# A change to a kernel

A Trainium2 kernel in Tile. Each change is traced through the code before it is run; then its result is given, and at the end why.

## The reference

~~~python
import jax, jax.numpy as jnp
from jax import lax
import numpy as np
D_MODEL = 1024
BATCH = 1
SEQ = 1024
DEPTH = 2
FOX_HEADS = 8
FOX_HEAD_DIM = 64
FOX_WIDTH = FOX_HEADS * FOX_HEAD_DIM
RET_HEADS = 4
RET_HEAD_DIM = 128
RET_WIDTH = RET_HEADS * RET_HEAD_DIM
MIX_WIDTH = FOX_WIDTH + RET_WIDTH
IN_COLS = 3 * FOX_WIDTH + FOX_HEADS + 4 * RET_WIDTH
D_FF = 4 * D_MODEL
Q_BLOCK = 128
RET_CHUNK = 128
ROPE_BASE = 10000.0
LN_EPS = 1e-5
GN_EPS = 1e-5
DEEPNORM_ALPHA = (2 * DEPTH) ** 0.25
DEEPNORM_BETA = (8 * DEPTH) ** -0.25
kernel_name = "fox_retention_hybrid_deepnorm"
SPLITS = [FOX_WIDTH, 2 * FOX_WIDTH, 3 * FOX_WIDTH, 3 * FOX_WIDTH + FOX_HEADS,
          3 * FOX_WIDTH + FOX_HEADS + RET_WIDTH, 3 * FOX_WIDTH + FOX_HEADS + 2 * RET_WIDTH,
          3 * FOX_WIDTH + FOX_HEADS + 3 * RET_WIDTH]
def layernorm(x, g, b):
    xf = x.astype(jnp.float32)
    mu = jnp.mean(xf, axis=-1, keepdims=True)
    var = jnp.mean(jnp.square(xf - mu), axis=-1, keepdims=True)
    y = (xf - mu) * lax.rsqrt(var + LN_EPS)
    return (y * g + b).astype(x.dtype)
def rotary(x):
    s, d = x.shape[1], x.shape[-1]
    half = d // 2
    inv_freq = ROPE_BASE ** (-jnp.arange(half, dtype=jnp.float32) / half)
    ang = jnp.arange(s, dtype=jnp.float32)[:, None] * inv_freq[None, :]
    cos = jnp.cos(ang)[None, :, None, :]
    sin = jnp.sin(ang)[None, :, None, :]
    x1, x2 = x[..., :half].astype(jnp.float32), x[..., half:].astype(jnp.float32)
    return jnp.concatenate([x1 * cos - x2 * sin, x1 * sin + x2 * cos], axis=-1).astype(x.dtype)
def fox_attention(q, k, v, log_f):
    b, s, h, d = q.shape
    n_blocks = s // Q_BLOCK
    scale = d ** -0.5
    c = jnp.cumsum(log_f.astype(jnp.float32), axis=1).transpose(0, 2, 1)
    qb = q.reshape(b, n_blocks, Q_BLOCK, h, d).transpose(1, 0, 2, 3, 4)
    cb = c.reshape(b, h, n_blocks, Q_BLOCK).transpose(2, 0, 1, 3)
    key_pos = jnp.arange(s)
    def block(args):
        i, q_i, c_i = args
        scores = jnp.einsum('bqhd,bkhd->bhqk', q_i, k).astype(jnp.float32) * scale
        bias = c_i[..., :, None] - c[..., None, :]
        q_pos = i * Q_BLOCK + jnp.arange(Q_BLOCK)
        causal = key_pos[None, :] <= q_pos[:, None]
        logits = jnp.where(causal, scores + bias, -jnp.inf)
        p = jax.nn.softmax(logits, axis=-1)
        return jnp.einsum('bhqk,bkhd->bqhd', p.astype(v.dtype), v)
    out = lax.map(block, (jnp.arange(n_blocks), qb, cb))
    return out.transpose(1, 0, 2, 3, 4).reshape(b, s, h * d)
def retention_chunkwise(q, k, v, gamma):
    b, s, h, dk = q.shape
    dv = v.shape[-1]
    n_chunks = s // RET_CHUNK
    log_g = jnp.log(gamma)
    idx = jnp.arange(RET_CHUNK, dtype=jnp.float32)
    diff = idx[:, None] - idx[None, :]
    decay_mask = jnp.where(diff >= 0,
                           jnp.exp(log_g[:, None, None] * jnp.maximum(diff, 0.0)), 0.0)
    xi = jnp.exp(log_g[:, None] * (idx + 1.0))[..., None]
    zeta = jnp.exp(log_g[:, None] * (RET_CHUNK - 1.0 - idx))[..., None]
    chunk_decay = jnp.exp(log_g * RET_CHUNK)[:, None, None]
    def to_chunks(t):
        return t.reshape(b, n_chunks, RET_CHUNK, h, t.shape[-1]).transpose(1, 0, 3, 2, 4)
    def step(state, inp):
        q_i, k_i, v_i = inp
        inner = jnp.einsum('bhqd,bhkd->bhqk', q_i, k_i) * decay_mask
        o = (jnp.einsum('bhqk,bhkv->bhqv', inner, v_i)
             + jnp.einsum('bhqd,bhdv->bhqv', q_i * xi, state))
        state = chunk_decay * state + jnp.einsum('bhkd,bhkv->bhdv', k_i * zeta, v_i)
        return state, o
    state0 = jnp.zeros((b, h, dk, dv), jnp.float32)
    _, out = lax.scan(step, state0, (to_chunks(q), to_chunks(k), to_chunks(v)))
    return out.transpose(1, 0, 3, 2, 4).reshape(b, s, h, dv)
def head_groupnorm(x, g):
    xf = x.astype(jnp.float32)
    mu = jnp.mean(xf, axis=-1, keepdims=True)
    var = jnp.mean(jnp.square(xf - mu), axis=-1, keepdims=True)
    return ((xf - mu) * lax.rsqrt(var + GN_EPS) * g).astype(x.dtype)
def hybrid_layer(x, w_in, w_out, w_ff1, w_ff2, ln1_g, ln1_b, ln2_g, ln2_b, b_forget, ret_gn_g, gamma):
    b, s, _ = x.shape
    proj = jnp.einsum('bsd,dc->bsc', x, w_in)
    fq, fk, fv, f_logit, rq, rk, rv, rg = jnp.split(proj, SPLITS, axis=-1)
    fshape = (b, s, FOX_HEADS, FOX_HEAD_DIM)
    log_f = jax.nn.log_sigmoid((f_logit + b_forget).astype(jnp.float32))
    fox_out = fox_attention(fq.reshape(fshape), fk.reshape(fshape), fv.reshape(fshape), log_f)
    rshape = (b, s, RET_HEADS, RET_HEAD_DIM)
    q_r = rotary(rq.reshape(rshape))
    k_r = rotary(rk.reshape(rshape)) * (RET_HEAD_DIM ** -0.5)
    ret = retention_chunkwise(q_r, k_r, rv.reshape(rshape), gamma)
    ret = head_groupnorm(ret, ret_gn_g).reshape(b, s, RET_WIDTH).astype(x.dtype)
    ret_out = jax.nn.silu(rg) * ret
    mixed = jnp.concatenate([fox_out.astype(x.dtype), ret_out], axis=-1)
    mix = jnp.einsum('bsc,cd->bsd', mixed, w_out)
    x = layernorm(DEEPNORM_ALPHA * x + mix, ln1_g, ln1_b)
    hid = jnp.square(jax.nn.relu(jnp.einsum('bsd,df->bsf', x, w_ff1)))
    ff = jnp.einsum('bsf,fd->bsd', hid, w_ff2)
    return layernorm(DEEPNORM_ALPHA * x + ff, ln2_g, ln2_b)
def setup_inputs(seed: int = 0) -> dict:
    key = jax.random.key(seed)
    ks = jax.random.split(key, 12)
    f32 = jnp.float32
    x = jax.random.normal(ks[0], (BATCH, SEQ, D_MODEL), f32)
    w_in = jax.random.normal(ks[1], (DEPTH, D_MODEL, IN_COLS), f32) * D_MODEL ** -0.5
    col = jnp.arange(IN_COLS)
    is_value = (((col >= SPLITS[1]) & (col < SPLITS[2]))
                | ((col >= SPLITS[5]) & (col < SPLITS[6])))
    w_in = w_in * jnp.where(is_value, DEEPNORM_BETA, 1.0).astype(f32)
    w_out = jax.random.normal(ks[2], (DEPTH, MIX_WIDTH, D_MODEL), f32) * (MIX_WIDTH ** -0.5 * DEEPNORM_BETA)
    w_ff1 = jax.random.normal(ks[3], (DEPTH, D_MODEL, D_FF), f32) * (D_MODEL ** -0.5 * DEEPNORM_BETA)
    w_ff2 = jax.random.normal(ks[4], (DEPTH, D_FF, D_MODEL), f32) * (D_FF ** -0.5 * DEEPNORM_BETA)
    ln1_g = 1.0 + 0.02 * jax.random.normal(ks[5], (DEPTH, D_MODEL), f32)
    ln1_b = 0.02 * jax.random.normal(ks[6], (DEPTH, D_MODEL), f32)
    ln2_g = 1.0 + 0.02 * jax.random.normal(ks[7], (DEPTH, D_MODEL), f32)
    ln2_b = 0.02 * jax.random.normal(ks[8], (DEPTH, D_MODEL), f32)
    b_forget = jax.random.uniform(ks[9], (DEPTH, FOX_HEADS), f32, 1.0, 5.0)
    ret_gn_g = 1.0 + 0.02 * jax.random.normal(ks[10], (DEPTH, RET_HEADS, RET_HEAD_DIM), f32)
    return {"x": x, "w_in": w_in, "w_out": w_out, "w_ff1": w_ff1, "w_ff2": w_ff2,
            "ln1_g": ln1_g, "ln1_b": ln1_b, "ln2_g": ln2_g, "ln2_b": ln2_b,
            "b_forget": b_forget, "ret_gn_g": ret_gn_g}
def reference(x, w_in, w_out, w_ff1, w_ff2, ln1_g, ln1_b, ln2_g, ln2_b, b_forget, ret_gn_g):
    gamma = 1.0 - jnp.exp2(-5.0 - jnp.arange(RET_HEADS, dtype=jnp.float32))
    for layer in range(DEPTH):
        x = hybrid_layer(x, w_in[layer], w_out[layer], w_ff1[layer], w_ff2[layer],
                         ln1_g[layer], ln1_b[layer], ln2_g[layer], ln2_b[layer],
                         b_forget[layer], ret_gn_g[layer], gamma)
    return x
_drawn_inputs = setup_inputs
def setup_inputs(seed=0):
    import zlib
    import numpy as np
    out = dict(_drawn_inputs(seed))
    spreads = {}
    factors = {'ret_gn_g': 8.0}
    for name, (base, spread) in spreads.items():
        noise = np.random.default_rng([zlib.crc32(name.encode()), seed]).standard_normal(out[name].shape)
        drawn = base * np.exp(spread * noise) if base else spread * noise
        out[name] = __import__('jax').numpy.asarray(drawn.astype(out[name].dtype))
    for name, factor in factors.items():
        out[name] = (out[name] * factor).astype(out[name].dtype)
    return out
~~~

## The kernel

This version passes the check below. Parts that the changes do not touch are left out, as marked.

~~~python
from contextlib import ExitStack
import numpy as np
import concourse.bass as bass
import concourse.tile as tile
from concourse import mybir
from concourse._compat import with_exitstack
F32 = mybir.dt.float32
F32R = mybir.dt.float32r
BF16 = mybir.dt.bfloat16
AF = mybir.ActivationFunctionType
ALU = mybir.AluOpType
PSUM = bass.MemoryType.PSUM
DRAM = bass.MemoryType.DRAM
P = 128
S = 1024
D = 1024
L = 2
FH, FD = 8, 64
RH, RD = 4, 128
NT = S // P
C_FQ, C_FK, C_FV = 0, 512, 1024
C_RQ, C_RK, C_RV, C_RG = 1544, 2056, 2568, 3080
ALPHA = (2 * L) ** 0.25
EPS = 1e-5
# ... lines 25 to 34 stand in the diff
    ang = np.arange(S, dtype=np.float32)[:, None] * inv.astype(np.float32)[None, :]
    rope = np.stack([np.cos(ang), np.sin(ang)], axis=1).astype(np.float32)
    eye = np.eye(P, dtype=np.float32)
    j, i = np.meshgrid(np.arange(P), np.arange(P), indexing="ij")
# ... lines 39 to 49 left out
def hybrid_trunk(ctx: ExitStack, tc, x, w_in, w_out, w_ff1, w_ff2, ln1_g, ln1_b, ln2_g, ln2_b,
                 b_forget, ret_gn_g, cst_d, rope_d, out):
    nc = tc.nc
    A, V, G, PE, SP = nc.scalar, nc.vector, nc.gpsimd, nc.tensor, nc.sync
    cp = ctx.enter_context(tc.tile_pool(name="cp", bufs=1))
    act = ctx.enter_context(tc.tile_pool(name="act", bufs=ACT_SLOTS))
    wp = ctx.enter_context(tc.tile_pool(name="wp", bufs=RING))
    dp = ctx.enter_context(tc.tile_pool(name="dp", bufs=1, space=DRAM))
    ps_mm = ctx.enter_context(tc.tile_pool(name="psmm", bufs=2, space=PSUM))
    ps_qk = ctx.enter_context(tc.tile_pool(name="psqk", bufs=2, space=PSUM))
    ps_tr = ctx.enter_context(tc.tile_pool(name="pstr", bufs=2, space=PSUM))
    ps_pv = ctx.enter_context(tc.tile_pool(name="pspv", bufs=2, space=PSUM))
    cst = cp.tile([P, 576], F32, tag="cst", name="cst")
    SP.dma_start(cst, cst_d)
    ident = cst[:, 0:128]
    keep2 = cst[:, 128:384]
    gq = cst[:, 512:544]
    gk = cst[:, 544:576]
    ibf = cp.tile([P, P], BF16, tag="ibf", name="ibf")
    V.tensor_copy(ibf, ident)
    mbf = cp.tile([P, P], BF16, tag="mbf", name="mbf")
# ... lines 71 to 77 stand in the diff
    v_d = dp.tile([S, FH, 2, FD], F32R, tag="v_d", name="v_d")
    c_d = dp.tile([FH, S], F32, tag="c_d", name="c_d")
    r_d = dp.tile([S, RH * RD], F32, tag="r_d", name="r_d")
    x_d = dp.tile([S, D], F32, tag="x_d", name="x_d")
    uid = [0]
    def nm(s):
        uid[0] += 1
        return f"{s}_{uid[0]}"
    rot = [0]
    def bank():
        rot[0] += 1
# ... lines 89 to 94 stand in the diff
            V.tensor_tensor(lo, src, hi.bitcast(F32), op=ALU.subtract)
        else:
            A.mul(hi, src, scale)
            V.scalar_tensor_tensor(lo, src, scale, hi.bitcast(F32), op0=ALU.mult, op1=ALU.subtract)
    specs, order = {}, []
    def spec(key, ap):
        specs[key] = ap
        order.append(key)
    for l in range(L):
        wi = w_in[l].rearrange("(k p) c -> p k c", p=P)
        wo = w_out[l].rearrange("(k p) c -> p k c", p=P)
        w1 = w_ff1[l].rearrange("(k p) c -> p k c", p=P)
# ... lines 107 to 111 left out
        for r in range(2):
            for name, c0 in (("rq", C_RQ), ("rk", C_RK), ("rg", C_RG), ("rv", C_RV)):
                block((name, r), c0 + 256 * r, 256)
        for p in range(FH // 2):
            for name, c0 in (("fq", C_FQ), ("fk", C_FK)):
                spec((l, name, p), wi[:, :, c0 + 128 * p : c0 + 128 * p + 128])
# ... lines 118 to 130 stand in the diff
        key = order[emitted[0]]
        emitted[0] += 1
        src = specs[key]
        _, kk, cc = src.shape
        st = wp.tile([P, kk, cc], F32, tag="wst", name=nm("wst"), bufs=2)
        SP.dma_start(st, src)
        hi = wp.tile([P, kk, cc], F32R, tag="whi", name=nm("whi"))
        lo = wp.tile([P, kk, cc], F32R, tag="wlo", name=nm("wlo"))
        split(hi, lo, st)
        loaded[key] = (hi, lo)
    def weight(*key):
        while emitted[0] < min(len(order), place[key] + 1 + AHEAD):
            load_next()
        return loaded.pop(key)
    def mm3(ps, lhs, rhs, ks, first=True, last=True):
        n = len(ks)
        for i, k in enumerate(ks):
            for j, (a, b) in enumerate(((1, 0), (0, 1), (0, 0))):
                PE.matmul(ps, lhs(a, k), rhs(b, k), start=first and i == 0 and j == 0,
                          stop=last and i == n - 1 and j == 2)
# ... lines 151 to 154 left out
        def tile(self, part, g, h):
            key = (part, g, h)
            if key not in self.t:
                self.t[key] = self.pool.tile([P, 4, 512], F32R, tag=self.tag, name=nm(self.tag))
            return self.t[key]
        def at(self, part, k, t0, n):
            t = self.t[(part, k // 4, t0 // 512)]
            return t[:, k % 4, t0 % 512 : t0 % 512 + n]
    def transpose_in(dst, src, tt, groups=2):
        for g in range(groups):
            tr = ps_tr.tile([P, 4, P], F32, tag="tr", name=nm("tr"))
            for j in range(4):
                PE.transpose(tr[:, j, :], src[:, (4 * g + j) * P : (4 * g + j + 1) * P], ident)
            o = (tt % 4) * P
            split(dst.tile(0, g, tt // 4)[:, :, o : o + P], dst.tile(1, g, tt // 4)[:, :, o : o + P], tr)
    def rstd_of(pool, mv, n):
        sd = pool.tile([P, n], F32, tag="sd", name=nm("sd"), bufs=2)
        G.tensor_scalar(sd, mv[:, :, 1], EPS, 1.0, op0=ALU.add, op1=ALU.mult)
        rs = pool.tile([P, n], F32, tag="rs", name=nm("rs"), bufs=2)
        G.tensor_tensor(rs, sd, half[:, 0:n], op=ALU.pow)
# ... lines 175 to 191 stand in the diff
            src = ps.rearrange("p (t h d) -> p t h d", t=nt, h=4)
            split(vt[:, :, :, 0, :], vt[:, :, :, 1, :], src)
            dst = v_d[t0 * P : (t0 + nt) * P, h0 : h0 + 4, :, :]
# ... lines 195 to 205 stand in the diff
        z = pool.tile([P, NT, FH], F32, tag="z", name=nm("z"), bufs=1)
        for tt in range(NT):
            ps = bank()
            mm3(ps[:, 0:264], lambda a, k: xT.at(a, k, tt * P, P), lambda b, k: wv[k // 4][b][:, k % 4, :], range(8))
            store(ps[:, 0:256], tt, 1, 4)
            V.tensor_tensor(z[:, tt, :], ps[:, 256:264], bf, op=ALU.add)
        return z
    def forget_sums(z, pool):
# ... lines 214 to 217 left out
        na, e, u, d, ru, ln, sp = (t(s) for s in ("f_na", "f_e", "f_u", "f_d", "f_ru", "f_ln", "f_sp"))
        V.scalar_tensor_tensor(na, zf, -1.0, zf, op0=ALU.mult, op1=ALU.min)
        A.activation(e, na, AF.Exp)
        V.tensor_scalar(u, e, 1.0, None, op0=ALU.add)
        V.scalar_tensor_tensor(d, u, -1.0, e, op0=ALU.add, op1=ALU.subtract)
        V.reciprocal(ru, u)
        A.activation(ln, u, AF.Ln)
        V.tensor_tensor(d, d, ru, op=ALU.mult)
# ... lines 226 to 239 stand in the diff
            for tp in range(NT // 2):
                ps = bank()
                for j in range(2):
# ... lines 243 to 250 stand in the diff
                rb = pool.tile([P, 2, 2, 2, 64], F32, tag="rb", name=nm("rb"), bufs=2)
                for j in range(2):
                    tt = 2 * tp + j
                    for h in range(2):
                        sc = gt[:, tt * RH + 2 * r + h : tt * RH + 2 * r + h + 1]
                        for o, tab in ((ra, cos), (rb, sin)):
                            V.scalar_tensor_tensor(o[:, j, h], p4[:, j, h], sc,
                                                   tab[:, tt, :].unsqueeze(1).broadcast_to([P, 2, 64]),
                                                   op0=ALU.mult, op1=ALU.mult)
                nat = pool.tile([P, 2, 2, 2, 64], F32, tag="n" + name, name=nm("n" + name), bufs=4 if natural is not None else 2)
                for j in range(2):
                    G.tensor_tensor(nat[:, j, :, 0, :], ra[:, j, :, 0, :], rb[:, j, :, 1, :], op=ALU.subtract)
# ... lines 263 to 275 stand in the diff
        kT = rotate("rk", gk, kn)
        gates = []
        for tp, ps in project("rg"):
            gt = pool.tile([P, 2, 256], F32, tag="gt", name=nm("gt"), bufs=4)
            A.activation(gt.rearrange("p a b -> p (a b)"), ps, AF.Silu)
# ... lines 281 to 327 stand in the diff
                ps = ps_mm.tile([P, 512], F32, tag="mm", name=nm("mm"))
# ... lines 329 to 339 stand in the diff
            t = pool.tile([P, RH * RD], F32, tag="rl", name=nm("rl"), bufs=1)
# ... lines 341 to 350 stand in the diff
            for part in range(2):
                kt = pool.tile([P, S], F32R, tag=f"ks{part}", name=nm("ks"), bufs=2)
# ... lines 353 to 421 stand in the diff
            cos = pool.tile([P, NT, 64], F32, tag="cos", name=nm("cos"))
# ... lines 423 to 443 stand in the diff
            for e in range(2):
# ... lines 445 to 467 stand in the diff
            if c < 4:
                return mix[c][:, part, t0 : t0 + n]
            return mr.at(part, c - 4, t0, n)
        with tc.tile_pool(name=f"p3_{l}", bufs=1) as pool:
            acc = []
            for tp in range(NT // 2):
                if tp == 0:
                    a = pool.tile([P, 2, D], F32, tag="acc", name=nm("acc"))
# ... lines 476 to 480 left out
            lg = pool.tile([P, D], F32, tag="lg", name=nm("lg"))
            lb = pool.tile([P, D], F32, tag="lb", name=nm("lb"))
# ... lines 483 to 488 left out
                        x1T.t[(part, g, hf)] = pool.tile([P, 4, 512], F32R, tag="x1T", name=nm("x1T"), bufs=8)
            stats = pool.tile([P, NT, 2, 6], F32, tag="stats", name=nm("stats"))
            for dq in range(4):
                w = {g: weight(l, "wo", dq, g) for g in (1, 0)}
                for tp in range(NT // 2):
# ... lines 494 to 498 left out
                    V.scalar_tensor_tensor(zz, zz, ALPHA, ps.rearrange("p (j n) -> p j n", j=2), op0=ALU.mult, op1=ALU.add)
                    if dq % 2 == 1:
                        for j in range(2):
                            V.bn_stats(stats[:, 2 * tp + j, dq // 2, :], acc[tp][:, j, 512 * (dq // 2) : 512 * (dq // 2) + 512])
                    if dq == 3:
# ... lines 504 to 555 stand in the diff
        layer(l, xT, nxt)
        xT = nxt
_INS = ['x', 'w_in', 'w_out', 'w_ff1', 'w_ff2', 'ln1_g', 'ln1_b', 'ln2_g', 'ln2_b', 'b_forget', 'ret_gn_g']
def kernel(**inputs):
# ... lines 560 to 563 left out
    def put(name, a):
        arrays[name] = a
        args.append(nc.dram_tensor(name, a.shape, mybir.dt.from_np(a.dtype), kind="ExternalInput").ap())
# ... lines 567 to 572 left out
    args.append(nc.dram_tensor("out_0_dram", (S, D), F32, kind="ExternalOutput").ap())
# ... lines 574 to 577 left out
~~~

## The check

Each version is built for the chip and then run in the instruction-level simulator with its race detector on. The run must end, and the outputs must be finite and agree with the reference within bounds. A version can fail by a data race, a semaphore race, a deadlock, NaN or inf, wrong values, a read of memory that it has not written, or a refusal by the build. The simulator fills memory that was never written with NaN and refuses most reads of bytes that still belong to an earlier tile. Tile gives a tile its slot at its first write; tiles of one tag take their slots in the order in which the code first writes them, while other ready work may be reordered; a deadlock over slots is found when the kernel is built. The race detector takes semaphore waits and drains, with what follows from them, as order. Queue order serves between TensorE's matmuls and transposes, except in the row-tile case below; on another engine it does not order a compute instruction's write after an earlier compute instruction's read, whatever the distance. It also counts as data races, when nothing orders them, two engines on one PSUM bank and 32-partition quadrant, reads included; two matmuls from different row tiles of one tiling mode into one bank and quadrant; and two Pool instructions in which different Q7 cores both read or both write the same 16 partitions, the cores being counted from each operand's start partition. A wait on an engine's compute instruction covers its earlier compute instructions. Most reads of SBUF or PSUM bytes last written under another tensor's name are refused, padding included.

## Change 1, to the kernel above

~~~diff
--- before.py
+++ after.py
@@ -25,10 +25,16 @@
 NEG = -1.0e30
 BIG = 3.0e38
 NM = 32
-CH = 2
+CHUNKS = [[2 * c, 2 * c + 1] for c in range(14)] + [[28, 29, 30, 31]]
+CUT_FROM = 5
 ACT_SLOTS = 11
 RING = 4
 AHEAD = 2
+SC_BUFS = 4
+PT_BUFS = 3
+DEPTH = 1
+LAG = 2
+FILL = (16, 16, 16, 16, 16, 16, 8, 8)
 def _consts():
     half = RD // 2
     inv = np.float32(10000.0) ** (-np.arange(half, dtype=np.float32) / np.float32(half))
@@ -71,7 +77,7 @@
     V.tensor_copy(mbf, cst[:, 384:512])
     half = cp.tile([P, 2], F32, tag="half", name="half")
     V.memset(half, -0.5)
-    ones = cp.tile([FH, S], F32, tag="ones", name="ones")
+    ones = cp.tile([FH, 512], F32, tag="ones", name="ones")
     V.memset(ones, 1.0)
     q_d = dp.tile([FH, 2, FD, S], F32R, tag="q_d", name="q_d")
     k_d = dp.tile([FH, 2, FD, S], F32R, tag="k_d", name="k_d")
@@ -89,6 +95,22 @@
         if rot[0] % 2:
             return ps_mm.tile([P, 512], F32, tag="mm", name=nm("mm"))
         return ps_qk.tile([P, 512], F32, tag="qk", name=nm("qk"))
+    waiting = []
+    def defer(n, fn):
+        waiting.append([n, fn])
+    def tick():
+        now = []
+        for it in waiting:
+            it[0] -= 1
+            if it[0] <= 0:
+                now.append(it)
+        for it in now:
+            waiting.remove(it)
+        for it in now:
+            it[1]()
+    def settle():
+        while waiting:
+            tick()
     def split(hi, lo, src, scale=1.0):
         if scale == 1.0:
             A.copy(hi, src)
@@ -118,13 +140,12 @@
         for dq in range(4):
             for g in (1, 0):
                 spec((l, "wo", dq, g), wo[:, 4 * g : 4 * g + 4, 256 * dq : 256 * dq + 256])
-        for c in range(NM // CH + 1):
-            if c < NM // CH:
-                for m in range(CH * c, CH * c + CH):
+        for i, c in enumerate(CHUNKS):
+            for cc in CHUNKS[0:2] if i == 0 else CHUNKS[i + 1 : i + 2]:
+                for m in cc:
                     spec((l, "w1", m), w1[:, :, P * m : P * m + P])
-            if c > 0:
-                for m in range(CH * (c - 1), CH * c):
-                    spec((l, "w2", m), w_ff2[l][P * m : P * m + P, :].unsqueeze(1))
+            for m in c:
+                spec((l, "w2", m), w_ff2[l][P * m : P * m + P, :].unsqueeze(1))
     place = {k: n for n, k in enumerate(order)}
     loaded, emitted = {}, [0]
     def load_next():
@@ -175,17 +196,18 @@
         nb = pool.tile([P, n], F32, tag="nb", name=nm("nb"), bufs=2)
         V.scalar_tensor_tensor(nb, mv[:, :, 0], -1.0, rs, op0=ALU.mult, op1=ALU.mult)
         return rs, nb
-    def layernorm(pool, z, st, g, b):
+    def layernorm(pool, z, st, g, b, cut=0):
         mv = pool.tile([P, 1, 2], F32, tag="mv", name=nm("mv"), bufs=2)
         V.bn_aggr(mv[:, 0, :], st)
         rs, nb = rstd_of(pool, mv, 1)
         A.activation(z, z, AF.Identity, bias=nb, scale=rs)
         V.tensor_tensor(z, z, g, op=ALU.mult)
-        V.tensor_tensor(z[:, 0:512], z[:, 0:512], b[:, 0:512], op=ALU.add)
-        G.tensor_tensor(z[:, 512:1024], z[:, 512:1024], b[:, 512:1024], op=ALU.add)
+        if cut:
+            V.tensor_tensor(z[:, 0:cut], z[:, 0:cut], b[:, 0:cut], op=ALU.add)
+        G.tensor_tensor(z[:, cut:D], z[:, cut:D], b[:, cut:D], op=ALU.add)
     def rows(ap, n):
         return ap.partition_broadcast(n)
-    def project_values(l, xT, pool):
+    def project_values(l, xT, pool, prepare):
         wv = [weight(l, "va", g) for g in range(2)]
         def store(ps, t0, nt, h0):
             vt = pool.tile([P, nt, 4, 2, FD], F32R, tag="vt", name=nm("vt"), bufs=2)
@@ -195,11 +217,13 @@
             SP.dma_start(dst.rearrange("(t p) h s d -> p t (h s d)", p=P).bitcast(F32),
                          vt.rearrange("p t h s d -> p t (h s d)").bitcast(F32))
         for tp in range(NT // 2):
+            prepare(tp + 1)
             ps = bank()
             for j in range(2):
                 mm3(ps[:, 256 * j : 256 * j + 256], lambda a, k: xT.at(a, k, (2 * tp + j) * P, P),
                     lambda b, k: wv[k // 4][b][:, k % 4, :], range(8))
             store(ps, 2 * tp, 2, 0)
+            tick()
         wv = [weight(l, "vb", g) for g in range(2)]
         bf = pool.tile([P, FH], F32, tag="bf", name=nm("bf"), bufs=1)
         SP.dma_start(bf, rows(b_forget[l], P))
@@ -226,14 +250,16 @@
         V.tensor_tensor(ln, ln, d, op=ALU.subtract)
         V.scalar_tensor_tensor(sp, zf, 0.0, ln, op0=ALU.min, op1=ALU.subtract)
         sums = pool.tile([FH, S], F32, tag="f_c", name=nm("f_c"), bufs=1)
-        for g in range(2):
-            tr = ps_tr.tile([FH, 512], F32, tag="tr", name=nm("tr"))
-            for j in range(4):
-                tt = 4 * g + j
-                PE.transpose(tr[:, j * P : (j + 1) * P], sp[:, tt * FH : (tt + 1) * FH], ident)
-            V.tensor_tensor_scan(sums[:, 512 * g : 512 * g + 512], ones[:, 0:512], tr,
-                                 0.0 if g == 0 else sums[:, 511:512], op0=ALU.mult, op1=ALU.subtract)
-        SP.dma_start(c_d, sums)
+        def finish():
+            for g in range(2):
+                tr = ps_tr.tile([FH, 512], F32, tag="tr", name=nm("tr"))
+                for j in range(4):
+                    tt = 4 * g + j
+                    PE.transpose(tr[:, j * P : (j + 1) * P], sp[:, tt * FH : (tt + 1) * FH], ident)
+                V.tensor_tensor_scan(sums[:, 512 * g : 512 * g + 512], ones, tr,
+                                     0.0 if g == 0 else sums[:, 511:512], op0=ALU.mult, op1=ALU.subtract)
+            SP.dma_start(c_d, sums)
+        defer(2, finish)
     def retention(l, r, xT, pool, cos, sin, gn):
         def project(name):
             w = [weight(l, (name, r), g) for g in range(2)]
@@ -243,8 +269,17 @@
                     mm3(ps[:, 256 * j : 256 * j + 256], lambda a, k: xT.at(a, k, (2 * tp + j) * P, P),
                         lambda b, k: w[k // 4][b][:, k % 4, :], range(8))
                 yield tp, ps
+                tick()
         def rotate(name, gt, natural):
             trans = []
+            def turn(nat):
+                tr = ps_tr.tile([P, 2, 2, P], F32, tag="tr", name=nm("tr"))
+                for h in range(2):
+                    for j in range(2):
+                        PE.transpose(tr[:, h, j, :], nat[:, j, h].rearrange("p a d -> p (a d)"), ident)
+                tq = pool.tile([P, 2, 2, P], F32, tag="t" + name, name=nm("t" + name), bufs=4)
+                A.copy(tq, tr)
+                trans.append(tq)
             for tp, ps in project(name):
                 p4 = ps.rearrange("p (t h a d) -> p t h a d", t=2, h=2, a=2)
                 ra = pool.tile([P, 2, 2, 2, 64], F32, tag="ra", name=nm("ra"), bufs=2)
@@ -263,13 +298,7 @@
                     G.tensor_tensor(nat[:, j, :, 1, :], ra[:, j, :, 1, :], rb[:, j, :, 0, :], op=ALU.add)
                 if natural is not None:
                     natural.append(nat)
-                tr = ps_tr.tile([P, 2, 2, P], F32, tag="tr", name=nm("tr"))
-                for h in range(2):
-                    for j in range(2):
-                        PE.transpose(tr[:, h, j, :], nat[:, j, h].rearrange("p a d -> p (a d)"), ident)
-                tq = pool.tile([P, 2, 2, P], F32, tag="t" + name, name=nm("t" + name), bufs=4)
-                A.copy(tq, tr)
-                trans.append(tq)
+                defer(2, lambda nat=nat: turn(nat))
             return trans
         qT = rotate("rq", gq, None)
         kn = []
@@ -281,47 +310,53 @@
             for j in range(2):
                 G.tensor_tensor(gt[:, j, :], gt[:, j, :], gn[:, 256 * r : 256 * r + 256], op=ALU.mult)
             gates.append(gt)
-        state = None
+        states = {}
+        def scores(tp, j, vt):
+            tt = 2 * tp + j
+            pa = ps_tr.tile([P, 512], F32, tag="tr", name=nm("tr"))
+            for h in range(2):
+                PE.matmul(pa[:, h * P : h * P + P], kT[tp][:, h, j, :], qT[tp][:, h, j, :], start=True, stop=True)
+            if tt < NT - 1:
+                for h in range(2):
+                    PE.matmul(pa[:, 256 + h * P : 256 + h * P + P], kn[tp][:, j, h].rearrange("p a d -> p (a d)"),
+                              vt[:, j, h, :], start=True, stop=True)
+            inner = pool.tile([P, 256], F32, tag="inner", name=nm("inner"), bufs=2)
+            V.tensor_tensor(inner, pa[:, 0:256], keep2, op=ALU.mult)
+            if tt < NT - 1:
+                states[tt + 1] = pool.tile([P, 256], F32, tag="state", name=nm("state"), bufs=3)
+                if tt == 0:
+                    V.tensor_copy(states[1], pa[:, 256:512])
+                else:
+                    V.tensor_tensor(states[tt + 1], states[tt], pa[:, 256:512], op=ALU.add)
+            return inner
+        def outputs(tp, j, vt, inner):
+            tt = 2 * tp + j
+            po = ps_pv.tile([P, 512], F32, tag="pv", name=nm("pv"))
+            for h in range(2):
+                hs = slice(h * P, h * P + P)
+                PE.matmul(po[:, hs], inner[:, hs], vt[:, j, h, :], start=True, stop=tt == 0)
+                if tt > 0:
+                    PE.matmul(po[:, hs], qT[tp][:, h, j, :], states[tt][:, hs], start=False, stop=True)
+            st = pool.tile([P, 2, 6], F32, tag="rst", name=nm("rst"), bufs=2)
+            mv = pool.tile([P, 2, 2], F32, tag="rmv", name=nm("rmv"), bufs=2)
+            for h in range(2):
+                V.bn_stats(st[:, h, :], po[:, h * P : h * P + P])
+                V.bn_aggr(mv[:, h, :], st[:, h, :])
+            rs, nb = rstd_of(pool, mv, 2)
+            on = pool.tile([P, 256], F32, tag="on", name=nm("on"), bufs=2)
+            for h in range(2):
+                hs = slice(h * P, h * P + P)
+                A.activation(on[:, hs], po[:, hs], AF.Identity, bias=nb[:, h : h + 1], scale=rs[:, h : h + 1])
+            G.tensor_tensor(on, on, gates[tp][:, j, :], op=ALU.mult)
+            SP.dma_start(r_d[tt * P : tt * P + P, 256 * r : 256 * r + 256], on)
+        def core(tp, vt):
+            inner = [scores(tp, j, vt) for j in range(2)]
+            defer(1, lambda: [outputs(tp, j, vt, inner[j]) for j in range(2)])
         for tp, ps in project("rv"):
-            vt = pool.tile([P, 2, 2, P], F32, tag="rvt", name=nm("rvt"), bufs=2)
+            vt = pool.tile([P, 2, 2, P], F32, tag="rvt", name=nm("rvt"), bufs=3)
             A.copy(vt.rearrange("p a b c -> p (a b c)"), ps)
-            for j in range(2):
-                tt = 2 * tp + j
-                pa = ps_tr.tile([P, 512], F32, tag="tr", name=nm("tr"))
-                for h in range(2):
-                    PE.matmul(pa[:, h * P : h * P + P], kT[tp][:, h, j, :], qT[tp][:, h, j, :], start=True, stop=True)
-                if tt < NT - 1:
-                    for h in range(2):
-                        PE.matmul(pa[:, 256 + h * P : 256 + h * P + P], kn[tp][:, j, h].rearrange("p a d -> p (a d)"),
-                                  vt[:, j, h, :], start=True, stop=True)
-                inner = pool.tile([P, 256], F32, tag="inner", name=nm("inner"), bufs=2)
-                V.tensor_tensor(inner, pa[:, 0:256], keep2, op=ALU.mult)
-                old = state
-                if tt < NT - 1:
-                    state = pool.tile([P, 256], F32, tag="state", name=nm("state"), bufs=2)
-                    if old is None:
-                        V.tensor_copy(state, pa[:, 256:512])
-                    else:
-                        V.tensor_tensor(state, old, pa[:, 256:512], op=ALU.add)
-                po = ps_pv.tile([P, 512], F32, tag="pv", name=nm("pv"))
-                for h in range(2):
-                    hs = slice(h * P, h * P + P)
-                    PE.matmul(po[:, hs], inner[:, hs], vt[:, j, h, :], start=True, stop=old is None)
-                    if old is not None:
-                        PE.matmul(po[:, hs], qT[tp][:, h, j, :], old[:, hs], start=False, stop=True)
-                st = pool.tile([P, 2, 6], F32, tag="rst", name=nm("rst"), bufs=2)
-                mv = pool.tile([P, 2, 2], F32, tag="rmv", name=nm("rmv"), bufs=2)
-                for h in range(2):
-                    V.bn_stats(st[:, h, :], po[:, h * P : h * P + P])
-                    V.bn_aggr(mv[:, h, :], st[:, h, :])
-                rs, nb = rstd_of(pool, mv, 2)
-                on = pool.tile([P, 256], F32, tag="on", name=nm("on"), bufs=2)
-                for h in range(2):
-                    hs = slice(h * P, h * P + P)
-                    A.activation(on[:, hs], po[:, hs], AF.Identity, bias=nb[:, h : h + 1], scale=rs[:, h : h + 1])
-                G.tensor_tensor(on, on, gates[tp][:, j, :], op=ALU.mult)
-                SP.dma_start(r_d[tt * P : tt * P + P, 256 * r : 256 * r + 256], on)
-    def project_qk(l, p, xT, pool):
+            defer(2, lambda tp=tp, vt=vt: core(tp, vt))
+    def project_qk(l, p, xT):
         for name, dst, scale in (("fq", q_d, FD**-0.5), ("fk", k_d, 1.0)):
             w = weight(l, name, p)
             for hf in range(2):
@@ -329,11 +364,12 @@
                 for k in range(8):
                     mm3(ps, lambda a, k: w[a][:, k, :], lambda b, k: xT.at(b, k, 512 * hf, 512), [k], k == 0, k == 7)
                     yield
-                ev = pool.tile([P, 2, 512], F32R, tag="ev", name=nm("ev"), bufs=1)
+                ev = wp.tile([P, 2, 512], F32R, tag="ev", name=nm("ev"), bufs=1)
                 split(ev[:, 0, :], ev[:, 1, :], ps, scale)
                 for a in range(2):
                     SP.dma_start(dst[2 * p + a, :, :, 512 * hf : 512 * hf + 512].rearrange("s d n -> d s n").bitcast(F32),
                                  ev[64 * a : 64 * a + 64].bitcast(F32))
+                tick()
                 yield
     def ret_transposes(mr, pool):
         for tt in range(NT):
@@ -341,10 +377,10 @@
             SP.dma_start(t, r_d[tt * P : tt * P + P, :])
             transpose_in(mr, t, tt, groups=1)
             yield
-    def attention(p, pool, vpad, mix, fill):
-        pv = [ps_pv.tile([P, 512], F32, tag="pv", name=nm("pv")) for _ in range(2)]
-        for e in range(2):
-            h = 2 * p + e
+    def attention(pool, vpad, mixes, fill):
+        pv, heads, pvq = {}, {}, []
+        def load(h):
+            e = h % 2
             qs = pool.tile([P, S], F32R, tag="qs", name=nm("qs"), bufs=2)
             SP.dma_start(qs.bitcast(F32), q_d[h].rearrange("s d n -> (s d) n").bitcast(F32))
             ks = []
@@ -353,69 +389,96 @@
                 for a in range(2):
                     SP.dma_start(kt[64 * a : 64 * a + 64].bitcast(F32), k_d[h, part].bitcast(F32))
                 ks.append(kt)
-            vp = vpad[e]
             for a in range(2):
-                SP.dma_start(vp[:, :, a, 64 * e : 64 * e + 64].bitcast(F32),
+                SP.dma_start(vpad[e][:, :, a, 64 * e : 64 * e + 64].bitcast(F32),
                              v_d[:, h, a, :].rearrange("(t p) d -> p t d", p=P).bitcast(F32))
             ncb = pool.tile([P, S], F32, tag="ncb", name=nm("ncb"), bufs=1)
             SP.dma_start(ncb, rows(c_d[h], P))
             ref = pool.tile([P, 4], F32, tag="ref", name=nm("ref"), bufs=2)
             G.tensor_scalar(ref, ncb.rearrange("p (a b) -> p a b", b=256)[:, :, 0], -1.0, 1.0, op0=ALU.mult, op1=ALU.mult)
-            for qq in range(4):
-                n = 256 * (qq + 1)
-                rel = pool.tile([P, S], F32, tag="rel", name=nm("rel"), bufs=2)
-                G.tensor_scalar(rel[:, 0:n], ncb[:, 0:n], ref[:, qq : qq + 1], 1.0, op0=ALU.add, op1=ALU.mult)
-                probs = []
-                for rb in (2 * qq, 2 * qq + 1):
-                    ne = (rb + 1) * P
-                    sc = pool.tile([P, S], F32, tag="sc", name=nm("sc"), bufs=3)
-                    mx = None
-                    for c0 in range(0, n, 512):
-                        w = min(512, n - c0)
-                        we = min(w, ne - c0)
-                        ps = ps_qk.tile([P, 512], F32, tag="qk", name=nm("qk"))
-                        last = c0 + w == n
-                        for part in range(2):
-                            PE.matmul(ps[:, 0:w], qs[:, rb * P : rb * P + P], ks[part][:, c0 : c0 + w],
-                                      start=part == 0, stop=part == 1 and not last)
-                        if last:
-                            o = rb * P - c0
-                            PE.matmul(ps[:, o : o + P], ibf, mbf, start=False, stop=True)
-                        m2 = pool.tile([P, 1], F32, tag="mx", name=nm("mx"), bufs=6)
-                        V.tensor_tensor_reduce(out=sc[:, c0 : c0 + we], in0=ps[:, 0:we], in1=rel[:, c0 : c0 + we], scale=-1.0,
-                                               scalar=BIG if mx is None else mx, op0=ALU.add, op1=ALU.min, accum_out=m2)
-                        mx = m2
-                    sm = pool.tile([P, 1], F32, tag="sm", name=nm("sm"), bufs=4)
-                    A.activation(sc[:, 0:ne], sc[:, 0:ne], AF.Exp, bias=mx, scale=-1.0, accum_out=sm)
-                    ri = pool.tile([P, 1], F32, tag="ri", name=nm("ri"), bufs=4)
-                    V.reciprocal(ri, sm)
-                    G.tensor_scalar(sc[:, 0:ne], sc[:, 0:ne], ri, 1.0, op0=ALU.mult, op1=ALU.mult)
-                    probs.append(sc)
-                for jp in range(qq + 1):
-                    diag = jp == qq
-                    tr = ps_tr.tile([P, 4, P], F32, tag="tr", name=nm("tr"))
-                    js = (2 * jp + 1, 2 * jp) if diag else (2 * jp, 2 * jp + 1)
-                    for i, j in enumerate(js):
-                        for rb in range(2):
-                            if diag and i == 0 and rb == 0:
-                                continue
-                            PE.transpose(tr[:, 2 * i + rb, :], probs[rb][:, j * P : j * P + P], ident)
-                    pt = [pool.tile([P, 4, P], F32R, tag=f"pt{a}", name=nm("pt"), bufs=3) for a in range(2)]
-                    f = 1 if diag else 0
-                    if diag:
-                        for a in range(2):
-                            G.memset(pt[a][:, 0, :].bitcast(F32), 0.0)
-                    split(pt[0][:, f:4, :], pt[1][:, f:4, :], tr[:, f:4, :])
-                    o = pv[qq // 2][:, (qq % 2) * 256 : (qq % 2) * 256 + 256]
-                    for i, j in enumerate(js):
-                        for s, (a, b) in enumerate(((1, 0), (0, 1), (0, 0))):
-                            PE.matmul(o, vp[:, j, a, :], pt[b][:, 2 * i : 2 * i + 2, :],
-                                      start=e == 0 and qq % 2 == 0 and jp == 0 and i == 0 and s == 0,
-                                      stop=e == 1 and qq % 2 == 1 and diag and i == 1 and s == 2)
-                if e == 1 and qq % 2 == 1:
-                    hs = slice(512 * (qq // 2), 512 * (qq // 2) + 512)
-                    split(mix[:, 0, hs], mix[:, 1, hs], pv[qq // 2])
-                fill(qq + 1)
+            heads[h] = (qs, ks, ncb, ref)
+        def front(h, qq):
+            if h not in heads:
+                load(h)
+            qs, ks, ncb, ref = heads[h]
+            n = 256 * (qq + 1)
+            rel = pool.tile([P, S], F32, tag="rel", name=nm("rel"), bufs=2)
+            G.tensor_scalar(rel[:, 0:n], ncb[:, 0:n], ref[:, qq : qq + 1], 1.0, op0=ALU.add, op1=ALU.mult)
+            probs = []
+            for rb in (2 * qq, 2 * qq + 1):
+                ne = (rb + 1) * P
+                sc = pool.tile([P, S], F32, tag="sc", name=nm("sc"), bufs=SC_BUFS)
+                mx = None
+                for c0 in range(0, n, 512):
+                    w = min(512, n - c0)
+                    we = min(w, ne - c0)
+                    ps = ps_qk.tile([P, 512], F32, tag="qk", name=nm("qk"))
+                    last = c0 + w == n
+                    for part in range(2):
+                        PE.matmul(ps[:, 0:w], qs[:, rb * P : rb * P + P], ks[part][:, c0 : c0 + w],
+                                  start=part == 0, stop=part == 1 and not last)
+                    if last:
+                        o = rb * P - c0
+                        PE.matmul(ps[:, o : o + P], ibf, mbf, start=False, stop=True)
+                    m2 = pool.tile([P, 1], F32, tag="mx", name=nm("mx"), bufs=6)
+                    V.tensor_tensor_reduce(out=sc[:, c0 : c0 + we], in0=ps[:, 0:we], in1=rel[:, c0 : c0 + we], scale=-1.0,
+                                           scalar=BIG if mx is None else mx, op0=ALU.add, op1=ALU.min, accum_out=m2)
+                    mx = m2
+                sm = pool.tile([P, 1], F32, tag="sm", name=nm("sm"), bufs=4)
+                A.activation(sc[:, 0:ne], sc[:, 0:ne], AF.Exp, bias=mx, scale=-1.0, accum_out=sm)
+                ri = pool.tile([P, 1], F32, tag="ri", name=nm("ri"), bufs=4)
+                V.reciprocal(ri, sm)
+                G.tensor_scalar(sc[:, 0:ne], sc[:, 0:ne], ri, 1.0, op0=ALU.mult, op1=ALU.mult)
+                probs.append(sc)
+            return probs
+        def back(h, qq, probs):
+            for jp in range(qq + 1):
+                diag = jp == qq
+                tr = ps_tr.tile([P, 4, P], F32, tag="tr", name=nm("tr"))
+                js = (2 * jp + 1, 2 * jp) if diag else (2 * jp, 2 * jp + 1)
+                for i, j in enumerate(js):
+                    for rb in range(2):
+                        if diag and i == 0 and rb == 0:
+                            continue
+                        PE.transpose(tr[:, 2 * i + rb, :], probs[rb][:, j * P : j * P + P], ident)
+                pt = [pool.tile([P, 4, P], F32R, tag=f"pt{a}", name=nm("pt"), bufs=PT_BUFS) for a in range(2)]
+                f = 1 if diag else 0
+                if diag:
+                    for a in range(2):
+                        G.memset(pt[a][:, 0, :].bitcast(F32), 0.0)
+                split(pt[0][:, f:4, :], pt[1][:, f:4, :], tr[:, f:4, :])
+                pvq.append((h, qq, jp, js, pt))
+                if len(pvq) > LAG:
+                    values(*pvq.pop(0))
+        def values(h, qq, jp, js, pt):
+            p, e = h // 2, h % 2
+            diag = jp == qq
+            if (p, qq // 2) not in pv:
+                pv[(p, qq // 2)] = ps_pv.tile([P, 512], F32, tag="pv", name=nm("pv"))
+            bank_ = pv[(p, qq // 2)]
+            o = bank_[:, (qq % 2) * 256 : (qq % 2) * 256 + 256]
+            for i, j in enumerate(js):
+                for s, (a, b) in enumerate(((1, 0), (0, 0), (0, 1))):
+                    PE.matmul(o, vpad[e][:, j, a, :], pt[b][:, 2 * i : 2 * i + 2, :],
+                              start=e == 0 and qq % 2 == 0 and jp == 0 and i == 0 and s == 0,
+                              stop=e == 1 and qq % 2 == 1 and diag and i == 1 and s == 2)
+            if e == 1 and qq % 2 == 1 and diag:
+                hs = slice(512 * (qq // 2), 512 * (qq // 2) + 512)
+                if p not in mixes:
+                    mixes[p] = act.tile([P, 2, S], F32R, tag="act", name=nm("mix"))
+                split(mixes[p][:, 0, hs], mixes[p][:, 1, hs], bank_)
+        steps = [(h, qq) for h in range(FH) for qq in range(4)]
+        pend = []
+        for st in steps:
+            pend.append((st, front(*st)))
+            if len(pend) > DEPTH:
+                (h, qq), probs = pend.pop(0)
+                back(h, qq, probs)
+            fill(*st)
+        for (h, qq), probs in pend:
+            back(h, qq, probs)
+        while pvq:
+            values(*pvq.pop(0))
     def layer(l, xT, nxt):
         src = x if l == 0 else x_d
         with tc.tile_pool(name=f"p1_{l}", bufs=1) as pool:
@@ -423,21 +486,34 @@
             sin = pool.tile([P, NT, 64], F32, tag="sin", name=nm("sin"))
             rp = rope_d.rearrange("(t p) s d -> p t s d", p=P)
             gn = pool.tile([P, RH * RD], F32, tag="gn", name=nm("gn"))
+            staged = {}
+            def fetch(tp):
+                xs = act.tile([P, 2, D], F32, tag="act", name=nm("xs"))
+                for j in range(2):
+                    SP.dma_start(xs[:, j, :], x[(2 * tp + j) * P : (2 * tp + j + 1) * P, :])
+                staged[tp] = xs
+            def prepare(tp):
+                if l == 0 and tp < NT // 2:
+                    for j in range(2):
+                        transpose_in(xT, staged[tp][:, j, :], 2 * tp + j)
             if l == 0:
-                for tp in range(NT // 2):
-                    xs = act.tile([P, 2, D], F32, tag="act", name=nm("xs"))
-                    for j in range(2):
-                        SP.dma_start(xs[:, j, :], x[(2 * tp + j) * P : (2 * tp + j + 1) * P, :])
-                    for j in range(2):
-                        transpose_in(xT, xs[:, j, :], 2 * tp + j)
+                fetch(0)
+                load_next()
+                load_next()
+                for tp in range(1, NT // 2):
+                    fetch(tp)
+                prepare(0)
             SP.dma_start(cos, rp[:, :, 0, :])
             SP.dma_start(sin, rp[:, :, 1, :])
             SP.dma_start(gn, rows(ret_gn_g[l].rearrange("h d -> (h d)"), P))
-            z = project_values(l, xT, pool)
+            z = project_values(l, xT, pool, prepare)
             forget_sums(z, pool)
             for r in range(2):
                 retention(l, r, xT, pool, cos, sin, gn)
-        mix = []
+            for _ in project_qk(l, 0, xT):
+                pass
+            settle()
+        mix = {}
         mr = Tokens(act, "act")
         with tc.tile_pool(name=f"p2_{l}", bufs=1) as pool:
             vpad = []
@@ -445,23 +521,18 @@
                 vp = pool.tile([P, NT, 2, P], F32R, tag=f"vp{e}", name=nm("vp"))
                 V.memset(vp[:, :, :, 64 * (1 - e) : 64 * (1 - e) + 64].bitcast(F32), 0.0)
                 vpad.append(vp)
-            for _ in project_qk(l, 0, xT, pool):
-                pass
             def rest():
                 for p in range(1, FH // 2):
-                    yield from project_qk(l, p, xT, pool)
+                    yield from project_qk(l, p, xT)
                 yield from ret_transposes(mr, pool)
             work = rest()
-            def fill(n):
-                for _ in range(2 * n):
+            done = [0, 0.0]
+            def fill(h, qq):
+                done[1] += FILL[h] * (qq + 1) / 10
+                while done[0] < done[1]:
+                    done[0] += 1
                     next(work, None)
-            for p in range(FH // 2):
-                m = act.tile([P, 2, S], F32R, tag="act", name=nm("mix"))
-                attention(p, pool, vpad, m, fill)
-                mix.append(m)
-                if p == FH // 2 - 2:
-                    for _ in range(36 * (p + 1)):
-                        pass
+            attention(pool, vpad, mix, fill)
             for _ in work:
                 pass
         def mixed(part, c, t0, n):
@@ -504,52 +575,63 @@
                         for j in range(2):
                             tt = 2 * tp + j
                             layernorm(pool, acc[tp][:, j, :], stats[:, tt], lg, lb)
-                            transpose_in(x1T, acc[tp][:, j, :], tt)
+                            defer(2, lambda tp=tp, j=j, tt=tt: transpose_in(x1T, acc[tp][:, j, :], tt))
+                        tick()
             lg2 = pool.tile([P, D], F32, tag="lg", name=nm("lg"))
             lb2 = pool.tile([P, D], F32, tag="lb", name=nm("lb"))
             SP.dma_start(lg2, rows(ln2_g[l], P))
             SP.dma_start(lb2, rows(ln2_b[l], P))
             stats2 = pool.tile([P, NT, 2, 6], F32, tag="stats2", name=nm("stats2"))
-            def ff1(m):
-                w = weight(l, "w1", m)
-                hid = act.tile([P, 2, S], F32R, tag="act", name=nm("hid"))
-                for hf in range(2):
-                    hs = slice(512 * hf, 512 * hf + 512)
-                    ps = bank()
-                    mm3(ps, lambda a, k: w[a][:, k, :], lambda b, k: x1T.at(b, k, 512 * hf, 512), range(8))
-                    r = pool.tile([P, 512], F32, tag="relu", name=nm("relu"), bufs=1)
-                    A.activation(r, ps, AF.Relu)
-                    A.activation(hid[:, 0, hs], r, AF.Square)
-                    G.tensor_tensor(r, r, r, op=ALU.mult)
-                    V.tensor_tensor(hid[:, 1, hs], r, hid[:, 0, hs].bitcast(F32), op=ALU.subtract)
-                return hid
-            def ff2(c, hids):
-                w = [weight(l, "w2", CH * c + i) for i in range(CH)]
+            ws, hid = {}, {}
+            def ff1(m, hf):
+                if hf == 0:
+                    ws[m] = weight(l, "w1", m)
+                    hid[m] = act.tile([P, 2, S], F32R, tag="act", name=nm("hid"))
+                w = ws[m]
+                hs = slice(512 * hf, 512 * hf + 512)
+                ps = bank()
+                mm3(ps, lambda a, k: w[a][:, k, :], lambda b, k: x1T.at(b, k, 512 * hf, 512), range(8))
+                r = pool.tile([P, 512], F32, tag="relu", name=nm("relu"), bufs=1)
+                A.activation(r, ps, AF.Relu)
+                A.activation(hid[m][:, 0, hs], r, AF.Square)
+                G.tensor_tensor(r, r, r, op=ALU.mult)
+                V.tensor_tensor(hid[m][:, 1, hs], r, hid[m][:, 0, hs].bitcast(F32), op=ALU.subtract)
+                tick()
+            def ff2(ms):
+                w = {m: weight(l, "w2", m) for m in ms}
+                final = ms[-1] == NM - 1
                 for tt in range(NT):
                     z = acc[tt // 2][:, tt % 2, :]
                     for dh in range(2):
                         ds_ = slice(512 * dh, 512 * dh + 512)
                         ps = bank()
-                        mm3(ps, lambda a, f: hids[f][:, a, tt * P : tt * P + P], lambda b, f: w[f][b][:, 0, ds_], range(CH))
-                        if c == 0:
+                        mm3(ps, lambda a, f: hid[f][:, a, tt * P : tt * P + P], lambda b, f: w[f][b][:, 0, ds_], ms)
+                        if ms[0] == 0:
                             V.scalar_tensor_tensor(z[:, ds_], z[:, ds_], ALPHA, ps, op0=ALU.mult, op1=ALU.add)
                         else:
                             V.tensor_tensor(z[:, ds_], z[:, ds_], ps, op=ALU.add)
-                        if c == NM // CH - 1:
+                        if final:
                             V.bn_stats(stats2[:, tt, dh, :], z[:, ds_])
-                    if c == NM // CH - 1:
-                        layernorm(pool, z, stats2[:, tt], lg2, lb2)
+                    if final:
+                        layernorm(pool, z, stats2[:, tt], lg2, lb2, 512 if tt >= CUT_FROM and nxt is None else 0)
                         if nxt is None:
                             SP.dma_start(out[tt * P : tt * P + P, :], z)
                         else:
                             SP.dma_start(x_d[tt * P : tt * P + P, :], z)
-                            transpose_in(nxt, z, tt)
-            prev = None
-            for c in range(NM // CH + 1):
-                cur = [ff1(m) for m in range(CH * c, CH * c + CH)] if c < NM // CH else None
-                if prev is not None:
-                    ff2(c - 1, prev)
-                prev = cur
+                            defer(2, lambda z=z, tt=tt: transpose_in(nxt, z, tt))
+                            tick()
+            for hf in range(2):
+                for c in CHUNKS[0:2]:
+                    for m in c:
+                        ff1(m, hf)
+                if hf == 0:
+                    settle()
+            for i, c in enumerate(CHUNKS):
+                if i > 0 and i + 1 < len(CHUNKS):
+                    for m in CHUNKS[i + 1]:
+                        for hf in range(2):
+                            ff1(m, hf)
+                ff2(c)
     xT = Tokens(act, "act")
     for l in range(L):
         nxt = Tokens(act, "act") if l + 1 < L else None
~~~

### Trace

1. The diff, hunk by hunk.
- Constants: `CHUNKS` (fourteen pairs and one four), `CUT_FROM`, `SC_BUFS`, `PT_BUFS`, `DEPTH`, `LAG`, `FILL`.
- `ones` shrinks to 512 columns.
- `defer`/`tick`/`settle` are added as a trace-time queue.
- w1/w2 specs are reordered.
- `layernorm` gets `cut`.
- `project_values` calls `prepare(tp + 1)` and `tick`.
- `forget_sums` defers its transposes and scan.
- `rotate` defers `turn`; retention is split into `scores`/`outputs`, with `state` 3 and `rvt` 3.
- `project_qk`: `ev` moves to `wp`.
- Attention becomes `front`/`back`/`values` over 32 steps; mix tiles are allocated at first use.
- Layer: xs is prefetched; pair 0 is projected in p1; `fill` is paced by `FILL`.
- p3: transposes are deferred; ff1/ff2 run over `CHUNKS`.

2. `ones` is [8, 512] and the scan writes 512 columns from a 512-column `tr`. Shapes agree. `finish` is traced two ticks later, inside the rq loop, so `c_d` is written long before p2.

3. Weight order. Specs give w1 0..3, w2 0,1, w1 4,5, w2 2,3, and so on; at i=13 w1 28..31 then w2 26,27; at i=14 w2 28..31. The loops ask in the same order. The four w1 (or four w2) held at once equal `RING = 4`. Copies loaded ahead wait for a slot, but the matmuls that free one do not depend on them.

4. Layer 0 xs. Four xs tiles take 4 of 11 act slots, and `prepare(0)` adds 4 xT tiles: 8. `prepare(2)` comes after xs 0 and 1 are consumed, so 2+4+4 = 10. Trip tp=1 runs `prepare(2)` and reads tokens of half 0 only; trip 2 reads half 1 rows 4 and 5, already transposed. Closed by `prepare(tp + 1)` standing before the matmuls.

5. Is retention short of slots? The queue after rv trip 1 holds `[core1, outputs0]`, so core1 is traced before outputs0 while `inner` has two slots. core1's inner write waits for outputs0's matmuls. Those need inner 0, `states[1]`, `vt` 0 and pv banks, none of which depends on core1; other ready work may be reordered, so no cycle. `states[4]` waits in the same way on `outputs(0, 1)`, which reads `states[1]`. `vt` 0 is last read at the tick of trip 2, before trip 3 takes a fourth tile: three suffice.

6. The leftovers of r=0, core3 and outputs2, run in the first tick of r=1; outputs3 in the second. `trq` slot 0 is free then, since outputs0 was traced earlier. `settle()` ends p1 inside the pool. The lambdas deferred inside the rq, rk and rv loops bind `nat`, or `tp` and `vt`, as defaults.

7. Attention, vpad. `load(h)` overwrites `vpad[e]`, last read for head h-2. `back(h-2, 3)` follows `front(h-1, 0)`, and its last two queue entries pop by `back(h-1, 1)`, before `front(h, 0)`. The start flag goes to the first matmul of each pv bank; FIFO order keeps the later ones accumulating.

8. Attention, q and k. Who writes `q_d` and `k_d` for heads 2 and 3 before `load(2)` reads them? The writer is `project_qk(l, 1, xT)`, advanced only by `next(work, None)` in `fill`. Per `hf` it yields eight times in `for k in range(8)` and once after the two DMAs: 9. Two halves make 18, two names 36. The DMA of fk, half 1, is traced only in the 36th `next`.

9. Counting the calls. `done[1] += FILL[h] * (qq + 1) / 10`: head 0 adds 1.6+3.2+4.8+6.4 = 16, head 1 another 16. After `fill(1, 3)` the total is 32, at most 33 `next` calls with rounding. The next step runs `front(2, 0)` before its `fill`, and `front` calls `load(2)`. The old pacing gave 2·(1+2+3+4) = 20 per head, 40 after two heads, which covered 36.

10. So at `load(2)`, calls 28 to 32 have traced five of the eight k-steps of fk half 1, and `SP.dma_start(dst[2 * p + a, :, :, 512 * hf ...` for `k_d`, columns 512 to 1023, is not yet traced. `load` reads `SP.dma_start(kt[64 * a : 64 * a + 64].bitcast(F32), k_d[h, part].bitcast(F32))`, all 1024 columns. Tile follows code order, so the read takes no dependency on a later write; the later DMA becomes a write after a read. No reordering can repair this.

11. Does something else write those bytes? `k_d` is written only by `project_qk`; p=0 writes rows 0 and 1. In layer 0, `k_d[2]`, columns 512 on, has never been written. The stated fill of unwritten memory is NaN.

12. Following it. `front(2, 0)` and `front(2, 1)` use keys below 512, which are good. `front(2, 2)` has n=768 and c0=512, w=256: the matmul takes `ks[part][:, 512:768]`, from the half of `k_d[2]` that `load(2)` reads unwritten. Pair 2 is worse: after four heads 64 calls against 72. For pair 3 there are 96 against 108, with even fk half 0 (call 99) missing. In layer 1 the same reads would find layer 0's keys, so finite but wrong, though layer 0 fails first.

13. The rest, briefly. After dq=3, transposes for tt 6,7 remain deferred; `ff1(0, 0)` ticks them and `settle()` precedes hf=1. In layer 0's last ff2, tt=7's transpose remains and runs in the first tick of layer 1, before tp=2 reads half 1. Its source is acc[3], whose allocation is in lines left out. nxt's second half waits for hid slots, freed by matmuls that do not need it.

14. Space. The `ones` cut gives 2 KiB back and `ev` in `wp` adds 4 KiB everywhere, for p3 net +2 KiB. p2 loses `ev` and gains one `sc`, so net +2 KiB as well; p1 gains 5 KiB. By bytes p2: about 4872 + 90112 + 46336 + 83968 = 225288 plus small tiles. That is above the 208 KiB figure, but the passing code by the same count is 223240, so the build's limit is higher; 224 KiB (229376) still holds it. The exact limit is not printed.

15. Weighing. The certain fault is step 10: `load(2)` reads half of `k_d[2]` before the code has written it, on every schedule. Unwritten DRAM holds NaN, so NaN is the expected sign; a report worded as a read of unwritten memory is the near alternative. A refusal over space is possible but less likely.

Verdict before the run: it produces NaN or inf (chance of passing: 4 in 100).

### Result

The version produced NaN or inf.

~~~text
NonfiniteError: k_d_89 has 32768 nan elements, 50%
~~~

## Trying a fix

Steps 8 to 12 found this fault. `k_d[h, part]` holds 64 × 1024 = 65536 elements; 32768, 50%, is the unwritten second half at `load(2)`. `FILL` must reach 36, 72 and 108 calls before heads 2, 4 and 6.

~~~diff
--- before.py
+++ after.py
@@ -35,5 +35,5 @@
 DEPTH = 1
 LAG = 2
-FILL = (16, 16, 16, 16, 16, 16, 8, 8)
+FILL = (18, 18, 18, 18, 18, 18, 8, 8)
 def _consts():
     half = RD // 2
~~~

Each pair of heads now adds 36, and `while done[0] < done[1]` rounds up, so every q and k write is traced before its load. `mixes[2]` is first written before call 109 opens the `mr` tiles, so the 11 act slots hold three mixes beside eight xT tiles. No tile or byte is added. Surplus calls meet `next(work, None)` harmlessly. The risk left is a fault in attention or p3 that the NaN hid. Chance of passing: 87 in 100.

The patched version passed the check.

The run confirms that 36 calls per pair are enough: no NaN is left and the kernel's output, which depends on both layers, agrees with the reference within the bounds. It shows this in the simulator only, since the patched version was not run on a chip. The patch cures the fault by tracing the writes before the loads and adds no wait of its own. It gives up the pace of 16 per head. `load` still enforces nothing; it is the other place to mend, by advancing `work` before its reads.

## Why change 1 failed

The deciding rule is Tile's dependency tracking: a read is ordered only behind writes that stand before it in the code. That unwritten memory is NaN comes from the check.

In the passing kernel `fill(qq + 1)` drew 2·(1+2+3+4) = 20 calls per head, 40 before pair 1, and so kept ahead of the 36.

By the code a chip would be harmed too (not run): leftover bytes as keys in layer 0, layer 0's keys in layer 1.

The trace in hindsight. Steps 8 to 11 decided it, and they hold: 36 calls are needed and 32 or 33 are made.

The recounts hold as well: pair 2 has 64 calls against 72, pair 3 has 96 against 108 with fk half 0 due in call 99, and the p2 sum is 225288 bytes. The first run stopped at the earlier read, so neither the later pairs nor the stale keys of layer 1 were seen to fail.

Step 14's doubt is settled: the build accepted the space. Step 13 rested partly on a left-out line, the source's allocation. The patched version passed with that deferred transpose in place, so it does no harm under the check.

To carry over. Where a generator advanced by a pacing budget writes scratch that a later load reads, count its yields up to the last write and compare that with the calls made before each load. Do this again whenever the budget, the yields or the place of a load changes.
